# A change to a kernel

A Trainium2 kernel in raw Bass. Each change is traced through the code before it is run; then its result is given, and at the end why.

## The inputs

From the reference program:

~~~python
D_MODEL = 1024
BATCH = 1
SEQ = 512
DEPTH = 1
EPS = 1e-6
N_MOD = 6
CONV_WIDTH = D_MODEL
CONV_KERNEL = 31
MLSTM_HEADS = 4
MLSTM_HEAD_DIM = D_MODEL // MLSTM_HEADS
MLSTM_WIDTH = MLSTM_HEADS * MLSTM_HEAD_DIM
QK_CONV = 4
CHUNK = 64
D_FF = ((8 * D_MODEL + 3 * 256 - 1) // (3 * 256)) * 256
N_GLU = 2 * CONV_WIDTH
N_QK = 2 * MLSTM_WIDTH
N_V = MLSTM_WIDTH
N_O = MLSTM_WIDTH
N_IF = 2 * MLSTM_HEADS
N_MERGE = 2 * D_MODEL
N_IN = N_GLU + N_QK + N_V + N_O + N_IF + N_MERGE
IN_SPLITS = (N_GLU, N_GLU + N_QK, N_GLU + N_QK + N_V, N_GLU + N_QK + N_V + N_O,
             N_GLU + N_QK + N_V + N_O + N_IF)
F_BIAS_OFFSET = N_GLU + N_QK + N_V + N_O + MLSTM_HEADS
DEPTH_2 = 2
N_MIXERS = 3
BLOCK = 128
ROPE_THETA = 500000.0
ROPE_FRAC = 4
NEG_INF = -1e30
A_HEADS = 8
A_QK_DIM = 128
A_ROPE_DIM = A_QK_DIM // ROPE_FRAC
A_NOPE_DIM = A_QK_DIM - A_ROPE_DIM
A_V_DIM = 128
A_KV_RANK = 256
IDX_HEADS = 16
IDX_DIM = 64
TOPK_MAX = 256
B_HEADS = 16
B_KV_HEADS = 4
B_WINDOW = 128
def setup_inputs(seed=0):
    out = dict(first_inputs(seed))
    for name, value in second_inputs(seed + 1).items():
        if name != "x":
            out[name + "_2"] = value
    return out
def setup_inputs(seed=0):
    import zlib
    import numpy as np
    out = dict(_drawn_inputs(seed))
    spreads = {}
    factors = {'conv_dw_b': 5.385,
     'conv_ln_b': 8.0,
     'b_conv_pw': 5.262,
     'qk_conv_b': 8.0,
     'mlstm_norm_g': 3.018,
     'g_mem_2': 8.0,
     'g_final_2': 8.7,
     'a_kv_norm_2': 8.0,
     'b_sinks_2': 30.759,
     'f_conv_b_2': 17.639,
     'g_ffn_2': 8.0}
    for name, (base, spread) in spreads.items():
        noise = np.random.default_rng([zlib.crc32(name.encode()), seed]).standard_normal(out[name].shape)
        drawn = base * np.exp(spread * noise) if base else spread * noise
        out[name] = __import__('jax').numpy.asarray(drawn.astype(out[name].dtype))
    for name, factor in factors.items():
        out[name] = (out[name] * factor).astype(out[name].dtype)
    return out
~~~

## The kernel

This version passes the check below. Parts that the changes do not touch are left out, as marked.

~~~python
from contextlib import ExitStack
import concourse.bass as bass
import concourse.mybir as mybir
import numpy as np
F32 = mybir.dt.float32
F32R = mybir.dt.float32r
I32 = mybir.dt.int32
ACT = mybir.ActivationFunctionType
ALU = mybir.AluOpType
AX = mybir.AxisListType.X
P = 128
T = 512
TB = T // P
D = 1024
DT = D // P
HEADS = 4
# ... lines 17 to 30 left out
SLOT = DT * 2 * P
# ... lines 32 to 40 left out
STAGES = [
    ("glu", 8), ("qk", 8), ("gates", 1), ("v", 4), ("o", 4),
    ("merge_mlstm", 4), ("merge_conv", 4), ("conv_pw", 4), ("mix_out", 4),
    ("a_mem", 2), *ffn_stages(0), ("a_keys", 1), ("a_idx", 4), ("a_kv", 1), ("a_qmem", 1), ("a_q", 4), ("a_uk", 1), ("a_uv", 1),
    ("a_out", 8), *ffn_stages(1),
    ("b_mem", 2), ("b_q", 4), ("b_k", 1), ("b_v", 1), ("b_qmem", 1), ("b_out", 8), *ffn_stages(2),
# ... lines 47 to 49 left out
SPLIT = {"a_uk", "a_uv", "a_out", "b_out", "glu", "qk", "a_q", "a_idx", "a_keys", "a_kv", "a_qmem", "b_q", "b_k", "b_v", "b_qmem", "gates", "v", "o", "merge_mlstm", "merge_conv", "conv_pw", "mix_out"} | {name for k in range(3) for name, _ in ffn_stages(k)}
def job_table():
    first, loaded, split, before, n, count = {}, {}, [], [], 0, [0, 0]
# ... lines 53 to 75 left out
def upper_counts():
# ... lines 77 to 81 left out
    for k in range(3):
# ... lines 83 to 85 left out
        for part, (_, tiles) in enumerate(PARTS):
# ... lines 87 to 89 left out
            for i in range(tiles // 2):
# ... lines 91 to 98 left out
                if i + 1 < tiles // 2:
                    did(k, part, i + 1, "half")
# ... lines 101 to 160 left out
def constants():
# ... lines 162 to 164 left out
    for name, half, heads in (("rot32", 16, 1), ("rot64", 8, 2)):
        m = np.zeros((P, P))
        for h in range(heads):
            for j in range(half):
                m[64 * h + half + j, 64 * h + j] = -1.0
                m[64 * h + j, 64 * h + half + j] = 1.0
# ... lines 171 to 217 left out
    def settle(self, but=0):
# ... lines 219 to 226 left out
def build(nc, io):
    ctx = ExitStack()
    with ctx:
# ... lines 230 to 257 left out
        arena = sb("arena", [P, ARENA])
        taken = [0]
        def region(*shape, at=None):
            if at is not None:
# ... lines 262 to 300 left out
        CONV_AT, QK_AT, V_AT, PROBS_AT = h_lo_at, h_lo_at + DT * T, w_split_at, LATE
# ... lines 302 to 324 left out
        token_plain = [token_halves[n][:, half] for n, half in ((0, 0), (1, 1), (0, 1), (1, 0))]
# ... lines 326 to 353 left out
        key_tiles = region(2, T, at=PROBS_AT)
# ... lines 355 to 361 left out
        kw_heads = k_heads
# ... lines 363 to 372 left out
        def tile(t):
            return q_tiles[:, t, :] if t < 8 else key_tiles[:, KEYS.index(t), :] if t in KEYS else idx_tiles[:, t - 9, :]
# ... lines 375 to 384 left out
        S = {n: sem(n) for n in (
# ... lines 386 to 394 left out
            "gates_scaled ups_scaled act_gate hid_made conv3_in conv3_ready sums_lower rot_ready rot_cos_ready rot_sin_ready rope_ready k_made k_taken "
            "v_made v_taken w_idx_turned w_idx_ready idx_dots relu_ready relu_used raw_ready dup_ready "
# ... lines 397 to 415 left out
        def block_of(k, m, half):
            return slot(FF_PARITY[k], DT, 2 * P)[:, DT // 2 * half:DT // 2 * (half + 1), m * P:(m + 1) * P]
        def pairs(eng, name, first=0, end=None):
            n0 = FIRST[name]
            assert JOBS[name] % 2 == 0
            with eng.Fori(first, JOBS[name] // 2 if end is None else end) as i:
# ... lines 422 to 445 left out
        LATE_TILES = {name: k * DT for k, name in enumerate(("a_mix", "ffn1", "b_mix", "ffn2"))}
        LATE_NO = {name: k for k, name in enumerate(LATE_TILES)}
        AFTER_FFN = ("a_mix", "b_mix", "last")
# ... lines 449 to 469 left out
        def norm_split(act, name, shift=None, first=0, end=DT):
            for c in range(first, end):
# ... lines 472 to 474 left out
                if shift is None:
# ... lines 476 to 479 left out
        def late_gain(name, c):
            if name == "a_mix":
                return modg[:, 0, c:c + 1]
            return col("g_mix", DT + c) if name == "b_mix" else col("g_ffn", c + (DT if name == "ffn2" else 0))
# ... lines 484 to 494 left out
        def late_squares(act, norm, name, j):
# ... lines 496 to 504 left out
            elif j >= 3:
# ... lines 506 to 512 left out
        def late_dve(dve, steps, norm, name, gate=None):
# ... lines 514 to 531 left out
            for j in range(DT):
# ... lines 533 to 536 left out
                if gate is None:
# ... lines 538 to 570 left out
        def norm_dve(dve, steps, name, src, dst, gain, shift=None):
# ... lines 572 to 576 left out
            for c in range(tiles):
                ins = nc.vector.scalar_tensor_tensor(out=dst[:, c, 0:w], in0=src[:, c, 0:w], scalar=gain(c),
                                                     in1=inv, op0=ALU.mult, op1=ALU.mult)
                if shift is not None:
# ... lines 581 to 588 left out
        def norm_dve_split(dve, steps, name, src, gain, shift=None):
# ... lines 590 to 598 left out
            def lower(c):
# ... lines 600 to 603 left out
                if shift is None:
# ... lines 605 to 622 left out
        def mem_groups(k):
            k_mem, v_mem = kv_of_mem[k]
            for t in range(2):
                for b in range(TB):
                    half = lambda e: slice(64 * e, 64 * e + 64)
                    yield dict(b=b, n=2 * MEM, mask=None, scale=0.125, heads=[(e * MEM, MEM) for e in range(2)], out=[part[:, t, :] for part in mem_split],
                               scores=[(MEM, q_mem[half(e), t, b * P:(b + 1) * P], k_mem[half(e), t, :]) for e in range(2)],
                               sums=[(64 * e, 64, [(v_mem[:, m, 64 * (2 * t + e):64 * (2 * t + e + 1)], e * MEM + m * P) for m in range(2)])
                                     for e in range(2)])
        def b_groups():
            for t in range(B_HEADS // 2):
                kv = t // 2
                for b in range(TB):
                    first = max(b - 1, 0)
                    n = (b + 1 - first) * P
                    half = lambda e: slice(64 * e, 64 * e + 64)
                    mask = con("band", 2 * P) if b else con("band", 2 * P)[:, P:]
                    yield dict(b=b, n=2 * n, mask=mask, scale=0.125, heads=[(e * (n + 1), n) for e in range(2)], out=[part[:, t, :] for part in out_split["b_out"]], sink=2 * t,
                               scores=[(n, tile(t)[half(e), b * P:(b + 1) * P], kw_heads[half(e), kv, first * P:(b + 1) * P])
# ... lines 642 to 655 left out
        def dot_before(n):
            earlier = [m for m in range(n) if dot_bank(m) is dot_bank(n)]
# ... lines 658 to 675 left out
        def _(sp):
# ... lines 677 to 727 left out
            for half in range(2):
                sp.dma_start(xT[:, 4 * half:4 * half + 4, :].rearrange("p a b -> p (a b)"),
                             io["x"][:, 4 * T * half:4 * T * (half + 1)]).then_inc(x_first_in[half], 16)
            for c in range(DT):
                sp.dma_start(ada_first[c], io["w_ada_first"][c]).then_inc(ada_first_in[c], 16)
                if c == 0:
                    src, dst, half = first_glu
                    sp.dma_start(dst[:, 0:half], src[:, 0:half]).then_inc(S["half_in"], 16)
                if c == 1:
                    sp.dma_start(dst[:, half:], src[:, half:]).then_inc(weights_in[0], 16)
# ... lines 738 to 748 left out
            load("merge_conv", DT, 2 * P, [(0, 2 * P, cut(w_in, merge0, merge0 + D, 2 * P))])
# ... lines 750 to 789 left out
            for name, lo in (("b_k", D), ("b_v", D + 2 * P), ("b_qmem", D + 4 * P)):
# ... lines 791 to 798 left out
        def _(pe):
# ... lines 800 to 834 left out
            def split_job(p, kc, width, rhs, waits, tiles=2, split=None, between=(), late=None, second=None):
                between = list(between)
                w = [(split or w_split)[p][:, part, 0:kc * width].rearrange("p (c n) -> p c n", n=width) for part in range(2)]
                order = [(m, c) for c in range(kc) for m in range(tiles)] if waits else [(m, c) for m in range(tiles) for c in range(kc)]
                for m, c in order:
                    if waits and m == 0:
                        pe.wait_ge(S[waits[0]], waits[1] + c + 1)
                    if second and (m, c) == (0, kc // 2):
                        pe.wait_ge(*second)
                    for wp, hp in ((0, 0), (0, 1), (1, 0)):
                        last = product_of(banks[2 * p + m], w[wp][:, c, m * P:(m + 1) * P], rhs(c, hp),
                                         c == 0 and wp + hp == 0, c == kc - 1 and wp == 1)
                    if between and (m * kc + c) % 2 == 1:
                        between.pop(0)()
                    if late and (m, c) == (1, 5):
                        late_mean(late)
                assert not between
                last.then_inc(product_done[p], 1)
# ... lines 853 to 905 left out
            def up_part(k, part):
                name = f"ffn{k}_up{part}"
                for i in range(JOBS[name] // 2):
# ... lines 909 to 911 left out
                    elif seven_at(k, part, i):
# ... lines 913 to 1177 left out
            split_job(start_next("merge_conv", 0), DT, 2 * P, h_parts, None)
# ... lines 1179 to 1187 left out
            split_job(start_next("merge_conv", 1), DT, 2 * P, h_parts, None, between=[mean_spread] + [later] * 7)
# ... lines 1189 to 1192 left out
            split_job(start_next("merge_conv", 2), DT, 2 * P, h_parts, None, between=[later] * 3 + [inverse_spread] + [later] * 4)
            split_job(start_next("merge_conv", 3), DT, 2 * P, h_parts, None)
# ... lines 1195 to 1219 left out
            def ffn(k):
                for part, (t0, n) in enumerate(PARTS):
                    up_part(k, part)
                    name, rhs, waits = f"ffn{k}_down{part}", lambda c, half: hid[half][:, c, :], ("hid_ready", 2 + FT * k + t0)
# ... lines 1224 to 1240 left out
            def attend(k, fill, early):
# ... lines 1242 to 1257 left out
                def sums(g):
# ... lines 1259 to 1262 left out
                    elif b == 0 and unit >= 2:
# ... lines 1264 to 1315 left out
            def turn_w_idx():
                pe.wait_ge(S["rope_ready"], 2)
# ... lines 1318 to 1331 left out
            def dots(first, end):
                for k in range(first, end):
                    t, b = DOTS[k]
                    pe.wait_ge(S["rope_ready"], 10 if k >= LATE_DOTS else 2 + t + 1)
                    if k == 0:
                        pe.wait_ge(S["w_idx_ready"], 1)
                    for e in range(2):
                        before = dot_before(2 * k + e)
                        if before is not None:
                            pe.wait_ge(S["relu_used"], before + 1)
                        half = slice(64 * e, 64 * e + 64)
                        nc.tensor.matmul(dot_bank(2 * k + e)[:, 0:(b + 1) * P], tile(9 + t)[half, b * P:(b + 1) * P],
                                         tile(17)[half, 0:(b + 1) * P], start=True, stop=True).then_inc(S["idx_dots"], 1)
# ... lines 1345 to 1385 left out
            for n in range(2 * TB):
                b, half = divmod(n, 2)
                if n == 0:
                    pe.wait_ge(S["relu_used"], (TB - 1) * IDX_HEADS)
                elif n >= 2:
                    pe.wait_ge(S["v_taken"], n - 1)
                for c in range(2):
                    for hp, wp in ((0, 0), (0, 1), (1, 0)):
                        last = product_of(banks[6 + n % 2], kv_split[hp][:, c, b * P:(b + 1) * P],
                                         uv[wp][:, c, half * T:(half + 1) * T], c == 0 and wp + hp == 0, c == 1 and hp == 1)
                last.then_inc(S["v_made"] if n < 2 * TB - 1 else product_done[p], 1)
            pe.wait_ge(S["rope_ready"], 18)
            pe.wait_ge(S["dup_ready"], 16)
# ... lines 1399 to 1403 left out
            late_mean("b_mix")
            late_product("b_q", "b_mix", late=False)
            pe.wait_ge(S["late_root"], LATE_NO["b_mix"] + 1)
# ... lines 1407 to 1420 left out
            p = start_split("b_qmem", 0)
# ... lines 1422 to 1432 left out
            pe.wait_ge(S["dup_ready"], 16 * 5)
            pe.wait_ge(S["rope_ready"], 28)
            b_fill = heads_part("b_out", ahead("b_out"), 2)
            attend(2, b_fill, {0: lambda: mem_queries(2 * DT - 3), 1: lambda: mem_queries(2 * DT - 2), 2: lambda: mem_queries(2 * DT - 1),
                               SUM_LAG: lambda: wait_emptied(pe, "b_qmem")})
# ... lines 1438 to 1458 left out
        def _(act):
# ... lines 1460 to 1476 left out
            def split_job(n):
                p, size = n % 2, SIZE[JOB_STAGE[n]]
                act.wait_ge(weights_in[p], LOADED[n])
                if n >= 2:
                    act.wait_ge(product_done[p], slot_before(n) // 2 + 1)
                nc.scalar.activation(split_of(JOB_STAGE[n], p)[:, 0, 0:size], slot(p, 1, size)[:, 0, :], ACT.Copy).then_inc(hi_ready[p], 1)
# ... lines 1483 to 1489 left out
            def split_ahead(name, take=None, last_first=False):
# ... lines 1491 to 1499 left out
                for i, u, p, use in turn_of(name, turns - 1):
                    n = slot_after(FIRST[name] + 2 * i + u)
                    ahead = n is not None and JOB_SPLIT[n]
# ... lines 1503 to 1577 left out
            def started(name, j):
                n = FIRST[name] + j
                p, use = one(name, j)
                after = slot_after(n)
                if JOB_SPLIT[after]:
                    split_job(after)
                else:
                    act.wait_ge(product_done[p], use + 1)
                return p
# ... lines 1587 to 1674 left out
                    if hd:
                        act.wait_ge(S["var_ready"], hd)
                    nc.scalar.activation(square[:, e, :], banks[2 + e][:], ACT.Square).then_inc(S["dev_square"], 1)
                if hd:
                    act.wait_ge(S["den_ready"], hd)
                nc.scalar.activation(n_squared, banks[6][:, 0:P], ACT.Square).then_inc(S["num_taken"], 1)
            def head_root(hd):
                act.wait_ge(S["var_used"], hd + 1)
                nc.scalar.activation(rstd[:, 0:P], rstd[:, 0:P], ACT.Sqrt).then_inc(S["head_root"], 1)
            for hd in range(HEADS):
                for j in range(TB):
                    act.wait_ge(S["logit_ready"], TB * hd + j + 1)
                    nc.scalar.activation(decay(j), decay(j), ACT.Exp).then_inc(S["decay_ready"], 1)
                take_tile(4 * hd)
                if hd == 0:
                    take_conv(1)
                take_tile(4 * hd + 1)
                take_head(hd)
                take_tile(4 * hd + 2)
                head_root(hd)
                take_tile(4 * hd + 3)
                if hd == 1:
                    take_conv(2)
            take_conv(3)
            act.wait_ge(S["row_sums"], 1)
            nc.scalar.activation(square[:, 0, 0:P], banks[4][:, 0:P], ACT.Copy).then_inc(S["rows_ready"], 1)
            for c in range(DT):
                act.wait_ge(S["ln_dev"], c + 1)
                if c == 0:
                    started("merge_conv", 0)
                    for m in range(2):
# ... lines 1706 to 1713 stand in the diff
            conv_gates(1)
            act.wait_ge(S["row_sums"], 2)
            nc.scalar.activation(square[:, 1, 0:P], banks[5][:, 0:P], ACT.Sqrt, bias=con("eps", 1)).then_inc(S["rows_ready"], 1)
            def activated(c):
                act.wait_ge(S["ln_scaled"], c + 1)
                nc.scalar.activation(conv(c), conv(c), ACT.Silu, bias=col("ln_b", c)).then_inc(S["ln_ready"], 1)
            def conv_upper(c):
                act.wait_ge(S["ln_ready"], c + 1)
                nc.scalar.activation(conv_split[0][:, c, :], conv(c), ACT.Copy).then_inc(S["conv_hi_ready"], 1)
            activated(0)
# ... lines 1724 to 1741 stand in the diff
            for k in range(4):
                act.wait_ge(S["angle_then_sum_ready"], k + 1)
                nc.scalar.activation(trig[:, k, :], trig[:, k, :], ACT.Sin)
            mixed_upper(2)
            p = started("conv_pw", 3)
            act.dma_start(xT[:].rearrange("p a b -> p (a b)"), io["x"]).then_inc(S["x_then_odd_rot_in"], 16)
            for m in range(2):
                act.wait_ge(S["mixed_ready"], 7 + m)
                nc.scalar.activation(halves(mixed_split[0][:, 6 + m, :]), plain(banks[2 * p + m][:]), ACT.Copy).then_inc(S["mixed_hi_ready"], 1)
            act.wait_ge(S["x_then_odd_rot_in"], 16)
            def sum_uppers(k, part, i):
                for e, made in enumerate((1, 3, 4, 4)):
                    act.wait_ge(S["angle_then_sum_ready"], SUMS[k, part, i] + made)
                    nc.scalar.activation(entries[k][e][0][:], entry_sums[k][e], ACT.Copy).then_inc(S["softplus_then_sums_upper"], 1)
            def block_uppers(k, part, i):
                n = FIRST[f"ffn{k}_up{part}"] + 2 * i
                act.wait_ge(weights_in[n % 2], LOADED[n])
                act.wait_ge(product_done[n % 2], slot_before(n) // 2 + 1)
                for e, block in ((4, (0, 0)), (5, (0, 1)), (6, (1, 1))):
                    nc.scalar.activation(entries[k][e][0][:], block_of(k, *block), ACT.Copy).then_inc(S["softplus_then_sums_upper"] if e < 6 else hi_ready[n % 2], 1)
            def first_product(k, part, i):
                act.wait_ge(S["g_turned_then_products"], PRODUCTS[k, part, i] + 1)
                nc.scalar.activation(up_gate[:, 1 - FF_PARITY[k], 0:HALF], banks[6][:, 0:HALF], ACT.Copy).then_inc(S["softplus_then_sums_upper"], 1)
            def token_upper(k, j):
                act.wait_ge(S["angle_then_sum_ready"], SUMS[k] + (3 if j in (2, 0) else 4))
                nc.scalar.activation(token_sums[j][0][:], token_plain[j], ACT.Copy).then_inc(S["softplus_then_sums_upper"], 1)
            def whole_tokens(k):
                for c in range(DT):
                    act.wait_ge(S["late_x"], LATE_TILES[f"ffn{k}"] + c + 1)
                    last = nc.scalar.activation(tokens_of(c), token_rows(xT[:, c, :]), ACT.Copy, scale=late_gain(f"ffn{k}", c))
                    if c % 4 == 3:
                        last.then_inc(S["softplus_then_sums_upper"], 1)
            def split_in_halves(n):
# ... lines 1775 to 1777 left out
                for half, done in ((slice(0, size // 2), S["softplus_then_sums_upper"]), (slice(size // 2, size), hi_ready[p])):
                    nc.scalar.activation(w_split[p][:, 0, half], slot(p, 1, size)[:, 0, half], ACT.Copy).then_inc(done, 1)
            def ffn(k):
# ... lines 1781 to 1836 left out
                        if first_pair:
                            token_upper(k, 1)
                            token_upper(k, 3)
                    if part < LAST:
                        for j in range(JOBS[down]):
                            n = slot_after(FIRST[down] + j)
                            if seven_at(k, part + 1, 0) and n == FIRST[f"ffn{k}_up{part + 1}"]:
                                sum_uppers(k, part + 1, 0)
                                block_uppers(k, part + 1, 0)
                            else:
                                split_job(n)
                if k == 2:
                    take = squares("last")
                    for j in range(DT):
                        if j == 0:
                            split_in_halves(FIRST[down] + 2)
                        elif j + 2 < DT:
                            split_job(FIRST[down] + j + 2)
                        take(j // 2, j % 2, *one(down, j))
                    act.wait_ge(S["square_used"], TILES_BEFORE["last"] + DT)
                    nc.scalar.activation(rstd[:, 0:P], banks[4][:, 0:P], ACT.Sqrt, bias=con("eps", 1)).then_inc(S["root_ready"], 1)
                    for c in range(LAST_POOL):
                        nc.scalar.activation(xT[:, c, :], xT[:, c, :], ACT.Copy, scale=col("g_last", c)).then_inc(S["mixed_ready"], 1)
                    act.wait_ge(S["rows_spread"], SPREADS + 2)
                    nc.scalar.activation(square[:, 0, :], banks[6][:], ACT.Copy).then_inc(S["rows_ready"], 1)
                    for c in range(LAST_POOL):
                        act.wait_ge(S["pool_tiles"], DT + TB - 1 + c + 1)
                        act.dma_start(io["out"].rearrange("(c p) t -> p c t", p=P)[:, c, :], xT[:, c, :]).then_inc(S["out_written"], 16)
                else:
                    late_stage(f"ffn{k}_down{LAST}", AFTER_FFN[k], (2, DT) if k == 0 else (2,))
            def late_stage(name, norm, in_halves=()):
                for j in range(DT):
# ... lines 1869 to 1882 stand in the diff
                out_of_job(name, 1, [(kv_of_mem[k][1][:, m, :], m, P, MEM) for m in range(2)])
            def out_of_job(name, j, parts):
                p, use = one(name, j)
                act.wait_ge(product_done[p], use + 1)
                for dst, m, r, w in parts:
                    last = nc.scalar.activation(dst, banks[2 * p + m][0:r, 0:w] if w < T else plain(banks[2 * p + m][0:r, :]), ACT.Copy)
                last.then_inc(bank_free[p], 1)
            def partner_rows(dst, src):
                for lo in (0, 8):
                    for head in (0, 64):
                        act.dma_start(dst[head + lo:head + lo + 8], src[head + 8 - lo:head + 16 - lo]).then_inc(S["rot_ready"], 16)
            def partner_halves(dst, src, landed):
                for lo in (0, 16):
                    act.dma_start(dst[lo:lo + 16], src[16 - lo:32 - lo]).then_inc(landed, 16)
            split_ahead("mix_out", squares("ffn0", 2), True)
            norm_root(act, "ffn0")
            memory_k("a_mem", 0)
            norm_split(act, "ffn0", lambda c: mod[:, 3 * DT + c:3 * DT + c + 1])
            memory_v("a_mem", 0)
            ffn(0)
            def take_tiles(dst):
                def take(i, u, p, use):
                    act.wait_ge(product_done[p], use + 1)
                    for m in range(2):
                        last = nc.scalar.activation(halves(dst[:, 4 * i + 2 * u + m, :]), plain(banks[2 * p + m][:]), ACT.Copy)
                    last.then_inc(bank_free[p], 1)
                return take
            def attend(k, output):
                g0, groups = GROUPS_BEFORE[k], ATTENTION[k] + ATTENTION[k + 1]
                def exps(g):
                    n = g0 + g
                    heads = groups[g]["heads"]
                    with_sink = 0 if groups[g].get("sink") is None else 1
# ... lines 1916 to 1994 left out
            for j in range(4):
# ... lines 1996 to 2002 left out
                if j < 2:
                    act.wait_ge(S["rot_ready"], 352)
                    act.wait_ge(S["rope_ready"], 10)
                else:
                    act.wait_ge(S["rope_ready"], 10 + 2 * j - 2)
# ... lines 2008 to 2021 left out
            act.dma_start(k_heads[0:32, :, :], tile(8)[0:32, :].rearrange("p (a n) -> p a n", a=1).to_broadcast([32, A_HEADS, T])).then_inc(S["dup_ready"], 16)
            p, use = one("a_uv", 0)
            for n in range(2 * TB):
                b, half = divmod(n, 2)
                if n < 2 * TB - 1:
                    act.wait_ge(S["v_made"], n + 1)
                else:
                    act.wait_ge(product_done[p], use + 1)
                nc.scalar.activation(halves(v_heads[:, b, half * T:(half + 1) * T]), plain(banks[6 + n % 2][:]),
                                     ACT.Copy).then_inc(S["v_taken"] if n < 2 * TB - 1 else bank_free[p], 1)
            attend(0, "a_out")
            late_stage("a_out", "ffn1")
            if 1 in SEVEN:
                whole_tokens(1)
            late_root_act(act, "ffn1")
            ffn(1)
            memory_k("b_mem", 1)
            memory_v("b_mem", 1)
            late_root_act(act, "b_mix")
            nc.scalar.activation(small[:, 125:126], con("zero", 1), ACT.Exp)
            for j in range(4):
                split_job(slot_after(FIRST["b_q"] + j))
                p, use = one("b_q", j)
                act.wait_ge(product_done[p], use + 1)
                for m in range(2):
                    last = nc.scalar.activation(halves(q_tiles[:, 2 * j + m, :]), plain(banks[2 * p + m][:]), ACT.Copy)
                last.then_inc(bank_free[p], 1)
                act.wait_ge(bank_free[p], use + 2)
                act.wait_ge(S["rot_sin_ready"], 18 + 2 * j)
                act.wait_ge(S["rope_ready"], 18)
                partner_rows(rot_sin, q_tiles[:, 2 * j:2 * j + 2, :])
            act.wait_ge(S["late_cols"], 1)
            nc.scalar.activation(small[:, 104:104 + TB], banks[4][:, 0:TB], ACT.Copy).then_inc(S["late_cols_taken"], 1)
            out_of_job("b_k", 0, [(halves(tile(KEYS[m])), m, P, T) for m in range(2)])
            p, use = one("b_k", 0)
            act.wait_ge(bank_free[p], use + 2)
            act.wait_ge(S["rot_sin_ready"], 18 + 8)
            partner_rows(rot_sin, key_tiles)
            split_job(slot_after(FIRST["b_k"]))
# ... lines 2061 to 2074 stand in the diff
                whole_tokens(2)
            late_root_act(act, "ffn2")
            ffn(2)
        @block.vector
        def _(dve):
            steps = Steps(dve, dve_steps)
            nc.vector.memset(rstd[:], 1.0).then_inc(S["start_ready"], 1)
            nc.vector.memset(banks[3][:], 0.0).then_inc(S["start_ready"], 1)
            dve.wait_ge(S["cons_in"], 16)
            def gains(scale, g):
                nc.vector.scalar_tensor_tensor(out=modg[:, 1, :], in0=scale, scalar=1.0,
                                               in1=cols[:, COL[g]:COL[g] + DT], op0=ALU.add, op1=ALU.mult).then_inc(S["modg_ready"], 1)
                dve.wait_ge(S["modg_ready"], 1)
            dve.wait_ge(S["cols_in"], 16)
            qk_w = cols[:, COL["qk_w"]:COL["qk_w"] + 16 * QW].rearrange("p (a b) -> p a b", b=QW)
            steps.did(nc.vector.tensor_tensor(qk_bb[:], qk_w[:, :, QW - 1], cols[:, COL["b_qk"]:COL["b_qk"] + 16], ALU.mult))
            steps.settle()
            steps.did(nc.vector.tensor_tensor(qk_bb[:], qk_bb[:], cols[:, COL["qk_b"]:COL["qk_b"] + 16], ALU.add))
            sinks = cols[:, COL["sinks"]:COL["sinks"] + B_HEADS]
            steps.did(nc.vector.tensor_scalar(sinks, sinks, -1.0, None, ALU.mult))
            scale_bias = small[:, 96:96 + DT]
            steps.did(nc.vector.tensor_scalar(scale_bias, cols[:, COL["b_ada"] + DT:COL["b_ada"] + 2 * DT], 1.0, None, ALU.add))
            for c in range(1, DT, 2):
                if c % 4 == 1:
                    dve.wait_ge(x_first_in[c // 4], 16)
                if c >= 2:
                    dve.wait_ge(S["square_used"], c - 1)
                nc.vector.tensor_tensor(square[:, 1, :], xT[:, c, :], xT[:, c, :], ALU.mult).then_inc(S["mix_square1"], 1)
            dve.wait_ge(S["root_ready"], 1)
            nc.vector.reciprocal(rstd[:, 0:P], rstd[:, 0:P]).then_inc(S["rows_inverse"], 1)
            def first_lower(c):
                dve.wait_ge(S["norm_hi"], c + 1)
# ... lines 2107 to 2253 left out
            def inverse_of_root(hd):
                dve.wait_ge(S["head_root"], hd + 1)
                nc.vector.reciprocal(rstd[:, 0:P], rstd[:, 0:P]).then_inc(S["rows_inverse"], 1)
            def normalise(hd):
                dve.wait_ge(S["rows_spread"], hd + 2)
                for e in range(2):
                    out = qk[:, 2 * hd + e, QW - 1:]
                    nc.vector.scalar_tensor_tensor(out=out, in0=out, scalar=col("mlstm_g", 2 * hd + e), in1=banks[7][:],
                                                   op0=ALU.mult, op1=ALU.mult).then_inc(S["hm_ready"], 1)
            def gate_tile(k):
                if k < 8:
                    return
                p, use = one("merge_mlstm", k % 8 // 2)
                dve.wait_ge(S["gate_sig"], k - 7)
                gate = o_gate[:, k - 8, :]
                nc.vector.tensor_tensor(halves(gate), halves(gate), plain(banks[k % 2][:]), ALU.mult).then_inc(S["tile_free"], 1)
                if k % 2:
                    dve.wait_ge(S["tile_free"], k + 1)
                    dve.sem_inc(bank_free[p], 1)
            def head_taps(hd, part):
                first = sum(CONV_TAPS) + sum(map(sum, CONV_HEADS[:hd])) + sum(CONV_HEADS[hd][:part])
                conv_taps(first, first + CONV_HEADS[hd][part])
            for hd in range(HEADS):
                logits(hd)
                head_taps(hd, 0)
                if hd:
                    normalise(hd - 1)
                gate_tile(4 * hd)
                head_weights(hd)
                head_taps(hd, 1)
                gate_tile(4 * hd + 1)
                head_taps(hd, 2)
                denominator(hd)
# ... lines 2287 to 2294 stand in the diff
            for c in range(DT):
                nc.vector.tensor_tensor(conv(c), conv(c), banks[4][:], ALU.subtract).then_inc(S["ln_dev"], 1)
            dve.wait_ge(S["rows_ready"], 2)
            nc.vector.reciprocal(square[:, 1, 0:P], square[:, 1, 0:P]).then_inc(S["rows_inverse"], 1)
            dve.wait_ge(S["rows_spread"], HEADS + 3)
            dve.wait_ge(S["ln_dev"], DT)
            for c in range(DT):
                nc.vector.scalar_tensor_tensor(out=conv(c), in0=conv(c), scalar=col("ln_g", c), in1=banks[6][:],
                                               op0=ALU.mult, op1=ALU.mult).then_inc(S["ln_scaled"], 1)
            for c in range(DT):
                dve.wait_ge(S["conv_hi_ready"], c + 1)
                nc.vector.tensor_tensor(conv_split[1][:, c, :], conv(c), conv_split[0][:, c, :].bitcast(F32),
                                        ALU.subtract).then_inc(S["conv_lo_ready"], 1)
            dve.wait_ge(S["pos_in"], 16)
            pos, turns = banks[7][:], banks[4][:]
            steps.did(nc.vector.tensor_copy(pos, pos_int))
            steps.settle()
            for k in range(4):
                width, quarter = "32" if k < 2 else "64", 0.25 if k % 2 == 0 else 0.0
                steps.did(nc.vector.tensor_scalar(ang, pos, con("inv" + width, 1), None, ALU.mult))
                steps.did(nc.vector.tensor_scalar(turns, pos, con("turn" + width, 1), quarter, ALU.mult, ALU.add))
                steps.settle()
                steps.did(nc.vector.tensor_scalar(turns, turns, ROUND, ROUND, ALU.add, ALU.subtract))
                for part in (TWO_PI_HI, TWO_PI_MID, TWO_PI_LO):
                    steps.settle()
                    steps.did(nc.vector.scalar_tensor_tensor(out=turns if part == TWO_PI_LO else ang, in0=turns, scalar=-part, in1=ang,
                                                             op0=ALU.mult, op1=ALU.add))
                steps.settle()
                if k % 2 == 0:
                    steps.did(nc.vector.tensor_scalar(turns, turns, np.pi / 2, None, ALU.add))
                    steps.settle()
# ... lines 2326 to 2355 left out
            def residual(name, tiles, gate=None, norm=None):
                def turn(i, u, p, use):
                    dve.wait_ge(product_done[p], use + 1)
                    for m in range(tiles):
                        t = tiles * (2 * i + u) + m
                        if gate is None:
# ... lines 2362 to 2367 left out
                if norm is None:
# ... lines 2369 to 2482 left out
            def down_sums(k, part, gate=None):
                name = f"ffn{k}_down{part}"
                for j in range(JOBS[name]):
                    p, use = one(name, j)
                    dve.wait_ge(product_done[p], use + 1)
                    for m in range(2):
                        t = 2 * j + m
                        src = plain(banks[2 * p + m][:])
                        if gate is None:
# ... lines 2492 to 2531 left out
            def turned(n, t, rows, slot, table, out, landed):
# ... lines 2533 to 2535 left out
                nc.vector.tensor_tensor(tile(t)[0:rows, :], tile(t)[0:rows, :], out[0:rows, :], ALU.add).then_inc(S["rope_ready"], 1)
# ... lines 2537 to 2552 left out
            def turned_tiles(j):
                for m in range(2):
                    dve.wait_ge(S["rope_ready"], 2 + 2 * j + m)
# ... lines 2556 to 2602 left out
            def attend(k, early=None):
                g0, groups = GROUPS_BEFORE[k], ATTENTION[k] + ATTENTION[k + 1]
                def logits(g):
# ... lines 2606 to 2611 left out
                    if sink is not None:
                        columns = probs[:, n % RING, 0:w + 2].rearrange("p (e k) -> p e k", e=2)[:, :, w // 2:]
                        nc.vector.tensor_copy(columns, cols[:, COL["sinks"] + sink:COL["sinks"] + sink + 2].rearrange("p (e k) -> p e k", k=1))
                    for e, (lo, keys) in enumerate(grp["heads"]):
                        src, out = score_bank(n, e)[:, 0:keys], probs[:, n % RING, lo:lo + keys]
                        mask, op = (grp["mask"], ALU.add) if grp["mask"] is not None else (con("zero", 1).to_broadcast([P, keys]), ALU.add)
# ... lines 2618 to 2620 left out
                def lowest(g):
                    n, sink = g0 + g, groups[g].get("sink")
                    if sink is None:
# ... lines 2624 to 2656 left out
            def ffn(k):
# ... lines 2658 to 2678 left out
                if k == 1:
                    late_dve(dve, steps, "b_mix", f"ffn1_down{LAST}")
# ... lines 2681 to 2716 left out
            late_root_dve(dve, steps, "b_mix")
# ... lines 2718 to 2720 left out
            for k, t in enumerate((*range(8), *KEYS)):
# ... lines 2722 to 2726 left out
                nc.vector.tensor_tensor(tile(t), turned, rot_cos[:, n % 2, :], ALU.add).then_inc(S["rope_ready"], 1)
            attend(2, {LAG: lambda: scaled_job("b_qmem", 0, [(q_mem[:, m, :], m, P) for m in range(2)])})
# ... lines 2729 to 2741 left out
        def _(pool):
# ... lines 2743 to 2751 left out
            def split_weights(*names, first=0):
                for name in names:
# ... lines 2754 to 2756 left out
                    elif JOBS[name] > 2:
# ... lines 2758 to 2777 left out
            def lower_job_in_halves(n, first):
                p, size = n % 2, SIZE[JOB_STAGE[n]]
                for half, ready, done in ((slice(0, size // 2), (S["softplus_then_sums_upper"], UPPER[first]), S["sums_lower"]),
                                          (slice(size // 2, size), (hi_ready[p], SPLITS_BEFORE[n] + 1), lo_ready[p])):
                    pool.wait_ge(*ready)
                    nc.gpsimd.tensor_tensor(w_split[p][:, 1, half], slot(p, 1, size)[:, 0, half], w_split[p][:, 0, half].bitcast(F32),
                                            ALU.subtract).then_inc(done, 1)
            def lower_in_halves(k, part, i):
                n = FIRST[f"ffn{k}_up{part}"] + 2 * i + 1
                p, half = n % 2, SLOT // 2
                raw = slot(p, 1, SLOT)[:, 0, :]
                pool.wait_ge(S["softplus_then_sums_upper"], UPPER[k, part, i, "half"])
                nc.gpsimd.tensor_tensor(w_split[p][:, 1, 0:half], raw[:, 0:half], w_split[p][:, 0, 0:half].bitcast(F32), ALU.subtract)
                pool.wait_ge(hi_ready[p], SPLITS_BEFORE[n] + 1)
                nc.gpsimd.tensor_tensor(w_split[p][:, 1, half:], raw[:, half:], w_split[p][:, 0, half:].bitcast(F32),
# ... lines 2793 to 2799 left out
            def ffn(k):
                for part, (_, tiles) in enumerate(PARTS):
                    for i in range(tiles // 2):
                        if seven_at(k, part, i):
                            entry_lowers(k, part, i)
                        else:
                            lower_job(f"ffn{k}_up{part}", 2 * i)
# ... lines 2807 to 2811 left out
                        else:
                            lower_job(f"ffn{k}_up{part}", 1)
# ... lines 2814 to 2819 left out
                    for j in range(JOBS[down]):
                        if j == 2:
                            lower_job_in_halves(FIRST[down] + 2, (k, "down_half"))
                        else:
                            lower_job(down, j)
            def lower_job(name, j, pieces=1):
                n = FIRST[name] + j
                lower_weights(name, n % 2, SPLITS_BEFORE[n], pieces)
            def lower_halves(name, j, nth):
                p, size = one(name, j)[0], SIZE[name]
                pool.wait_ge(S["half_upper"], nth)
                half = size // 2
                raw = slot(p, 1, size)[:, 0, :]
                nc.gpsimd.tensor_tensor(w_split[p][:, 1, 0:half], raw[:, 0:half], w_split[p][:, 0, 0:half].bitcast(F32),
                                        ALU.subtract).then_inc(S["half_lower"], 1)
                pool.wait_ge(hi_ready[p], SPLITS_BEFORE[FIRST[name] + j] + 1)
                nc.gpsimd.tensor_tensor(w_split[p][:, 1, half:size], raw[:, half:size], w_split[p][:, 0, half:size].bitcast(F32),
# ... lines 2837 to 2867 left out
            for j in range(2, 8):
                lower_job("glu", j)
            for j in range(7):
                lower_job("qk", j)
# ... lines 2872 to 2874 left out
            lower_job("qk", 7)
            lower_job("gates", 0)
            lower_halves("v", 0, 1)
            for j in range(1, 4):
                lower_job("v", j)
            for j in range(4):
                lower_job("o", j)
# ... lines 2882 to 2885 left out
            for j in range(4):
                lower_job("merge_mlstm", j)
            for j in range(2):
                lower_job("merge_conv", j)
# ... lines 2890 to 2892 left out
            for j in range(2, 4):
                lower_job("merge_conv", j)
            for j in range(4):
                lower_job("conv_pw", j)
            for j in range(4):
                lower_job("mix_out", j)
# ... lines 2899 to 2901 left out
            lower_job("a_idx", 0)
# ... lines 2903 to 2905 left out
            for j in range(1, 4):
                lower_job("a_idx", j)
            lower_job("a_kv", 0)
            def rope(tiles, table, rows, done):
                for k, t in enumerate(tiles):
                    n = done + k
                    if n >= 2:
                        pool.wait_ge(S["rope_ready"], n - 1)
# ... lines 2914 to 2918 left out
            lower_job("a_qmem", 0)
            lower_job("a_q", 0)
# ... lines 2921 to 2926 left out
            lower_job("a_q", 1, 4)
# ... lines 2928 to 2935 left out
            def turned_queries(pair):
                for t in (2 * pair, 2 * pair + 1):
                    n = 10 + t
                    pool.wait_ge(S["rot_cos_ready"], t + 1)
                    pool.wait_ge(S["rot_sin_ready"], n + 1)
                    nc.gpsimd.tensor_tensor(tile(t)[0:32, :], tile(t)[0:32, :], rot_q(pair)[0:32, t % 2, :], ALU.add).then_inc(S["rope_ready"], 1)
            lower_job("a_q", 2)
            p, use = one("a_uk", 0)
            pool.wait_ge(lo_ready[p], SPLITS_BEFORE[FIRST["a_uk"]])
            nc.gpsimd.memset(slot(p, 2, D).rearrange("p c (h n) -> p c h n", n=P)[:, :, :, 0:32], 0.0).then_inc(S["slot_zeroed"], 1)
            scaled_queries(0)
            lower_job("a_q", 3)
            turned_queries(0)
            scaled_queries(1)
            lower_job("a_uk", 0)
            turned_queries(1)
            scaled_queries(2)
            lower_job("a_uv", 0)
            turned_queries(2)
            scaled_queries(3)
            turned_queries(3)
            lower_job("a_out", ahead("a_out"), 4)
            lower_job("a_out", 1 - ahead("a_out"), 4)
            split_weights("a_out", first=1)
            ffn(1)
            for j in range(3):
                lower_job("b_q", j)
            pool.wait_ge(S["q_tables"], 4)
            def scaled_pair(j):
                emptied("b_q", j)
                rope((2 * j, 2 * j + 1), 2, P, 18 + 2 * j)
            scaled_pair(0)
            lower_job("b_q", 3)
            scaled_pair(1)
            lower_job("b_k", 0)
# ... lines 2971 to 2979 stand in the diff
            ffn(2)
            pool.wait_ge(S["rows_ready"], 4)
            for c in range(LAST_POOL):
                pool.wait_ge(S["mixed_ready"], DT + c + 1)
                nc.gpsimd.tensor_tensor(xT[:, c, :], xT[:, c, :], square[:, 0, :], ALU.mult).then_inc(S["pool_tiles"], 1)
def kernel(**inputs):
    import concourse.bacc as bacc
    from concourse.bass_utils import run_bass_kernel_spmd
    a = {k: np.ascontiguousarray(v) for k, v in inputs.items()}
    tiles = lambda v: v.reshape(-1, P).T
    b_in = a["b_in"][0]
    gates0 = 6 * D
    merge0 = gates0 + 2 * HEADS
    four = lambda v: np.pad(v.reshape(HEADS, 1), ((0, P - HEADS), (0, 0)))
    by_tap = lambda w: w.reshape(w.shape[0], -1, P).transpose(2, 1, 0).reshape(P, -1)
    parts = {
        "b_ada": tiles(a["b_ada"]), "c": tiles(a["c"]), "norm_mix_g": tiles(a["norm_mix_g"]), "b_glu": tiles(b_in[:2 * D]),
        "b_qk": tiles(b_in[2 * D:4 * D]), "b_o": tiles(b_in[5 * D:6 * D]), "b_merge": tiles(b_in[merge0:]),
        "dw_w": by_tap(a["conv_dw_w"][0]), "dw_b": tiles(a["conv_dw_b"]), "ln_g": tiles(a["conv_ln_g"]), "ln_b": tiles(a["conv_ln_b"]),
        "b_pw": tiles(a["b_conv_pw"]), "qk_w": by_tap(a["qk_conv_w"][0]), "qk_b": tiles(a["qk_conv_b"]),
        "mlstm_g": tiles(a["mlstm_norm_g"]), "spare": np.zeros((P, 24), np.float32), "norm_ffn_g": tiles(a["norm_ffn_g"]), "final_g": tiles(a["final_norm_g"]),
        "g_mix": tiles(a["g_mix_2"]), "g_ffn": tiles(a["g_ffn_2"]), "g_mem": tiles(a["g_mem_2"]), "g_last": tiles(a["g_final_2"]),
        "kv_g": tiles(a["a_kv_norm_2"]),
        "fconv_w": np.concatenate([by_tap(w) for w in a["f_conv_w_2"]], axis=1), "fconv_b": tiles(a["f_conv_b_2"]),
        "sinks": np.broadcast_to(a["b_sinks_2"][0], (P, B_HEADS)),
        "b_if": np.concatenate([four(b_in[gates0:gates0 + HEADS])[0:32], four(b_in[gates0 + HEADS:merge0])[0:96]], axis=0),
    }
    columns = np.concatenate([parts[name] for name, _ in COLUMNS], axis=1)
    assert columns.shape == (P, NCOL)
    by_rows = lambda w: w.reshape(DT, P, -1).transpose(1, 0, 2)
    w_ada, w_in = a["w_ada"][0], a["w_in"][0]
    shift_scale = by_rows(w_ada[:, 0:2 * D]).reshape(P, DT, 2, DT, P).transpose(3, 0, 1, 2, 4)
# ... lines 3012 to 3027 left out
~~~

## The check

Each version is built for the chip and then run in the instruction-level simulator with its race detector on. The run must end, and the outputs must be finite and agree with the reference within bounds. A version can fail by a data race, a semaphore race, a deadlock, NaN or inf, wrong values, a read of memory that it has not written, or a refusal by the build. The simulator fills memory that was never written with NaN and refuses most reads of bytes that still belong to an earlier tile.

## Change 1, to the kernel above

~~~diff
--- before.py
+++ after.py
@@ -1706,8 +1706,9 @@
                         last = nc.scalar.activation(halves(conv_gate[:, m, :]), plain(banks[2 * one("merge_conv", 0)[0] + m][:]), ACT.Sigmoid, bias=col("b_merge", m))
                     last.then_inc(bank_free[one("merge_conv", 0)[0]], 1)
                 nc.scalar.activation(xT[:, c, :], conv(c), ACT.Square).then_inc(S["ln_square"], 1)
-            def conv_gates(j):
-                p = started("merge_conv", j)
+            def conv_gates(j, p=None):
+                if p is None:
+                    p = started("merge_conv", j)
                 for m in range(2):
                     last = nc.scalar.activation(halves(conv_gate[:, 2 * j + m, :]), plain(banks[2 * p + m][:]), ACT.Sigmoid, bias=col("b_merge", 2 * j + m))
                 last.then_inc(bank_free[p], 1)
@@ -1724,18 +1725,20 @@
             for c in range(1, DT):
                 activated(c)
                 conv_upper(c - 1)
+                if c == DT // 2 + 1:
+                    third = started("merge_conv", 2)
             conv_upper(DT - 1)
-            conv_gates(2)
+            conv_gates(2, third)
             conv_gates(3)
             def mixed_upper(j):
                 p = started("conv_pw", j)
                 for m in range(2):
                     act.wait_ge(S["mixed_ready"], 2 * j + m + 1)
                     nc.scalar.activation(halves(mixed_split[0][:, 2 * j + m, :]), plain(banks[2 * p + m][:]), ACT.Copy).then_inc(S["mixed_hi_ready"], 1)
-            mixed_upper(0)
             act.wait_ge(S["mem_in"], 16)
             act.wait_ge(S["pool_tiles"], DT)
             nc.scalar.activation(mem_squares, memT.rearrange("p a b -> p (a b)"), ACT.Square).then_inc(S["mem_square"], 1)
+            mixed_upper(0)
             mixed_upper(1)
             act.wait_ge(S["row_sums"], 3)
             nc.scalar.activation(square[:, 0, 0:MEM // 4], banks[5][:, 0:MEM // 4], ACT.Sqrt, bias=con("eps", 1)).then_inc(S["rows_ready"], 1)
@@ -1869,14 +1872,17 @@
                     n = slot_after(FIRST[name] + j)
                     if j == 0:
                         nc.scalar.activation(small[:, 118 + LATE_NO[norm]:119 + LATE_NO[norm]], con("eps", 1), ACT.Sqrt)
+                    behind = norm == "b_mix" and j == DT - 2
                     if j + 2 in in_halves:
                         split_in_halves(n)
-                    elif j < DT - 1:
+                    elif j < DT - 1 and not behind:
                         split_job(n)
                     late_upper(act, norm, name, j)
                     if j == DT - 1:
                         split_job(n)
                     late_squares(act, norm, name, j)
+                    if behind:
+                        split_job(n)
             def memory_k(name, k):
                 out_of_job(name, 0, [(kv_of_mem[k][0][:, m, :], m, P, MEM) for m in range(2)])
             def memory_v(name, k):
@@ -2061,14 +2067,14 @@
             p, use = one("b_v", 0)
             act.wait_ge(S["late_cols_taken"], 1)
             act.wait_ge(product_done[p], use + 1)
+            act.wait_ge(S["rope_ready"], 28)
+            for head in (0, 64):
+                for half in (0, 64):
+                    act.dma_start(kw_heads[half:half + 64, head // 64:4:2, :], key_tiles[head:head + 64, :, :]).then_inc(S["dup_ready"], 16)
             for b in range(TB):
                 last = nc.scalar.activation(halves(v_groups[:, b, :]), plain(banks[2 * p + b // 2][:, (b % 2) * 2 * P:(b % 2 + 1) * 2 * P]), ACT.Copy,
                                             scale=small[:, 104 + b:105 + b])
             last.then_inc(bank_free[p], 1)
-            act.wait_ge(S["rope_ready"], 28)
-            for head in (0, 64):
-                for half in (0, 64):
-                    act.dma_start(kw_heads[half:half + 64, head // 64:4:2, :], key_tiles[head:head + 64, :, :]).then_inc(S["dup_ready"], 16)
             attend(2, "b_out")
             late_stage("b_out", "ffn2")
             if 2 in SEVEN:
@@ -2287,8 +2293,11 @@
                 head_taps(hd, 3)
                 square_of_root(hd)
                 gate_tile(4 * hd + 2)
+                if hd == HEADS - 1:
+                    inverse_of_root(hd)
                 head_taps(hd, 4)
-                inverse_of_root(hd)
+                if hd < HEADS - 1:
+                    inverse_of_root(hd)
                 gate_tile(4 * hd + 3)
             normalise(HEADS - 1)
             dve.wait_ge(S["rows_spread"], HEADS + 2)
@@ -2971,9 +2980,9 @@
             scaled_pair(2)
             lower_job("b_v", 0)
             scaled_pair(3)
-            lower_job("b_qmem", 0)
             emptied("b_k", 0)
             rope(KEYS, 2, P, 26)
+            lower_job("b_qmem", 0)
             lower_job("b_out", ahead("b_out"), 4)
             lower_job("b_out", 1 - ahead("b_out"), 4)
             split_weights("b_out", first=1)
~~~

### Trace

1. Inventory.
 - ACT: `conv_gates` takes an optional `p`.
 - ACT: `started("merge_conv", 2)` moves into the `activated`/`conv_upper` loop at c == 5. Touches `product_done`, `hi_ready`, and the conv_pw 0 upper in `w_split`.
 - ACT: `mixed_upper(0)` moves behind the `mem_squares` activation. Touches `mem_square`, `mixed_hi_ready`, `hi_ready`.
 - ACT `late_stage`: for b_mix, j = 6, `split_job(n)` follows `late_upper` and `late_squares`.
 - ACT: the wait for `rope_ready` 28 and four `kw_heads` DMAs (`dup_ready`) precede the `v_groups` copies out of the b_v banks.
 - DVE: for hd = 3, `inverse_of_root` precedes `head_taps(3, 4)`. Touches `rstd`, `rows_inverse`.
 - Pool: `lower_job("b_qmem", 0)` moves behind `rope(KEYS, 2, P, 26)`.

2. `conv_gates(1)` passes no `p`, so it calls `started` as before. `conv_gates(2, third)` skips it, and `third` was assigned at c = 5, inside `range(1, 8)`. A parity value of 0 is not None, so the test is right. `conv_gates(3)` starts job 3 itself. Each job is started once.

3. Can `started("merge_conv", 2)` at c = 5 wait for something ACT does later? It splits `slot_after` of job 2, the conv_pw job of that parity, after `product_done` of job 2.
 - PE runs job 2 with `between=[later] * 3 + [inverse_spread] + [later] * 4`.
 - `activated(0)` already needs `ln_scaled` 1. DVE gives that only after `rows_spread` HEADS + 3, which `inverse_spread` produces.
 - So by c = 5 the job has passed its middle. Its Pool lower, and the omitted Pool lines before that lower, are past too.
 - The banks of job 0 were released in the `ln_dev` loop.
 - `later` and the SP waits are in omitted lines. The printed remainder of the job, matmuls on loaded weights and `h_parts`, asks nothing of `activated(5..7)`.
 No cycle in what is printed.

4. Is the early write of conv_pw 0's upper safe? `act.wait_ge(product_done[p], slot_before(n) // 2 + 1)` puts it behind the last PE read of that `w_split` half. Per parity the `hi_ready` order stays: merge_conv 2 (split by start of job 0), conv_pw 0 (start of job 2). The other parity gets merge_conv 3, then conv_pw 1. Pool counts by `SPLITS_BEFORE` still match. The banks of job 2 keep their data until `conv_gates(2, third)` increments `bank_free`. ACT issues these reads after a real wait on the product.

5. `mixed_upper(0)` after the mem squares: does the mem wait need conv_pw 0's start? The squares wait on `mem_in` and `pool_tiles` DT. The SP lines for `mem_in` and the Pool lines for `pool_tiles` are omitted. Splits already issued are conv_pw 0 (step 3) and conv_pw 1 (`conv_gates(3)`). The split now delayed is conv_pw 2, behind the mem wait. A cycle would need the mem load queued behind a load that needs conv_pw 2 lowered; nothing printed shows that.

6. The same hunk for overlap. Writing `mem_squares` used to follow completion of conv_pw 0, which implied all `conv_lo_ready` steps. That protection is gone. Where `mem_squares` lies is omitted. Its explicit guard is `pool_tiles` DT, and `conv_gates(3)` still puts it after merge_conv's last product. The old order had finished only two of eight mixed tiles and one of four conv_pw jobs, so it never protected `conv_split` or the remaining mixed inputs. An overlap with the fp32 `conv` tiles would be exposed, since DVE may still subtract from them. This stays a residual risk, not a shown fault. On the semaphore side, `mem_square` has its single increment, and `rows_ready` 3 still comes after `mixed_upper(1)`.

7. `late_stage` with b_mix. At j = 6 the job order was split, upper, squares. Now it is upper, squares, split. At j = 7 the split still follows `late_upper`. The two splits have opposite parities and j = 6 still precedes j = 7, so `hi_ready` counts hold. Could `late_squares` at j = 6 wait for PE work that needs the delayed split? PE runs down job 7 on a split made at j = 5. The norm's sum on PE is `late_mean("b_mix")`, called before `late_product("b_q", "b_mix", late=False)`. So it is not inside a b_q job as the `late` branch of `split_job` would have it. The body of `late_squares` is omitted, but the printed order places no b_q product ahead of that sum. For ffn1, ffn2 and a_mix, `behind` is false.

8. `kw_heads` DMAs before the b_v copies: can `rope_ready` 28 depend on the b_v banks?
 - It needs Pool `rope(KEYS, 2, P, 26)` and the DVE adds.
 - Pool needs `emptied("b_k", 0)`, released by ACT's earlier `out_of_job("b_k", ...)`.
 - `partner_rows(rot_sin, key_tiles)` was issued earlier by ACT.
 - b_v's product was already awaited.
 - PE's b_qmem takes b_k's parity, and its bank release was earlier.
 No edge returns to the b_v release. Counts: one earlier DMA (16) plus four gives 80, equal to PE's `16 * 5`.

9. Did the old order make `dup_ready` 80 a proof that `v_groups` was complete? Issue of a DMA behind an ACTIVATE is not completion. The code itself waits `bank_free[p], use + 2` before `partner_rows` for its own copies. So PE could not soundly have taken `dup_ready` as proof of the copies; its own wait on b_v's bank lies, if anywhere, in omitted lines 1422 to 1432. DMA data: `key_tiles` are final at `rope_ready` 28 (18 + 10 adds). The destinations are disjoint by half and by `head // 64:4:2`. The b_qmem product could run beside these DMAs before as well.

10. Pool reorder. `rope(KEYS...)` waits `rope_ready` 25 for n = 26, reached by the query adds. It needs nothing from b_qmem. b_qmem's upper was made by `split_job(slot_after(FIRST["b_k"]))`, before ACT's wait for 28. Its lower follows the rope and PE's b_qmem gets it later. DVE's `scaled_job("b_qmem", ...)` is inside `attend(2)`, after the key adds. No cycle, and `lo_ready` order per parity is unchanged: b_qmem still precedes both b_out lowers.

11. DVE, hd = 3. `inverse_of_root(3)` waits `head_root` 4. ACT gives it after `take_tile(14)` and `var_used` 4. `gate_tile(14)` just before has waited `gate_sig` 7, so that tile was taken. `square_of_root(3)` also precedes. Nothing in ACT between them needs `head_taps(3, 4)`; `take_conv(3)` is after `head_root`. PE may now spread into `banks[7]` during those taps. For hd = 0 to 2 the spread already overlaps the next `head_taps(hd, 0)`, since `normalise` comes after them, so the taps do not hold that bank. `gate_tile(15)` reads `banks[1]`. The `rstd` handoff is `head_root` in, `rows_inverse` out, with its count order intact.

12. Weighing. Every moved wait whose feed is printed is fed by work that precedes it, and semaphore totals are unchanged. The riskiest new access is the earlier `mem_squares` write, held by `act.wait_ge(S["pool_tiles"], DT)` and the merge_conv waits; its placement is unseen. Next is the early wait for `rope_ready` 28, closed by `emptied("b_k", 0)` being met earlier on ACT. Forecast: it passes, with a data race from the omitted layout as the main alternative.

Verdict before the run: it passes the check (chance of passing: 79 in 100).

### Result

The version passed the check. It also gave the right result on a Trainium2 chip.

## Why change 1 passed

A near version failed with a data race:

~~~text
RaceCondition: Single-core race (core 0)
WRITE(arena) without proper synchronization with prior op READ(w_split1_52) which is PE instruction #7996, but this WRITE is only synchronized with PE instructions through #7921. The current op is SDMA packets on HWDGE queue of Activation (qActDynamicHW) engines 0,1,2,3,4,5,6,7,8,9,10,11,12,13,14,15 (#61 on engine 0).
Prior Instruction I-9907 :  PE Matmult out=[dt.float32@bank3_set+256:[[512, 128], [1, 256]]] in=[dt.float32r@w_split1_52_set:[[4096, 128], [1, 128], [128, 2]], dt.float32r@h_lo_50_set+384:[[4096, 128], [1, 128]]] start_tensor_calc=False stop_tensor_calc=False tile_size=(128, 128) tile_position=(0, 0) 
[cut]
~~~

From that version to this one:

~~~diff
--- before.py
+++ after.py
@@ -2065,11 +2065,11 @@
             partner_rows(rot_sin, key_tiles)
             split_job(slot_after(FIRST["b_k"]))
+            p, use = one("b_v", 0)
+            act.wait_ge(S["late_cols_taken"], 1)
+            act.wait_ge(product_done[p], use + 1)
             act.wait_ge(S["rope_ready"], 28)
             for head in (0, 64):
                 for half in (0, 64):
                     act.dma_start(kw_heads[half:half + 64, head // 64:4:2, :], key_tiles[head:head + 64, :, :]).then_inc(S["dup_ready"], 16)
-            p, use = one("b_v", 0)
-            act.wait_ge(S["late_cols_taken"], 1)
-            act.wait_ge(product_done[p], use + 1)
             for b in range(TB):
                 last = nc.scalar.activation(halves(v_groups[:, b, :]), plain(banks[2 * p + b // 2][:, (b % 2) * 2 * P:(b % 2 + 1) * 2 * P]), ACT.Copy,
~~~

The place that could most easily have broken is the `kw_heads` copies moved ahead of the `v_groups` activations. `kw_heads = k_heads` is a view whose placement is not printed; the near version's message shows the write to `arena` meeting PE's read of `w_split1_52`, so the destination of those copies, the only DMAs that the two versions order differently, shares bytes with that weight buffer.

The message gives the reader: a PE matmul into bank 3 with a 256-wide moving operand from `w_split1_52` and a stationary operand from `h_lo_50`. That shape fits the b_v product, whose results ACT reads as `banks[2 * p + b // 2]` in pieces of `2 * P` columns. The ACT-queue DMA was ordered only after PE instructions through #7921, while the read is #7996.

The two versions differ only in where `act.wait_ge(product_done[p], use + 1)` for b_v, with its `late_cols_taken` companion, stands. In the near version it came after the four `act.dma_start(kw_heads...)` lines; `rope_ready` 28 says nothing about b_v's matmuls. Here it stands before them, and the sequencer does not issue a DMA until that wait is met, so the last b_v matmul is complete. The `v_groups` activations never gave that protection; the wait did, and it kept its place ahead of the DMAs.

The trace in hindsight. The forecast was right, but the deciding hazard was not reached. Step 8 names the guard only in passing, "b_v's product was already awaited", and uses it against a deadlock. Step 9 checks `key_tiles` and disjoint destinations, not what else lives under `kw_heads`. Step 12 says "Next is the early wait for `rope_ready` 28, closed by `emptied("b_k", 0)`": that answers only a deadlock, and its choice of `mem_squares` as the riskiest new access passes over the `kw_heads` write. The demonstrated danger there is the overwrite, closed by `product_done` of b_v. Steps 3, 5, 6, 7 and 9 lean on left-out lines; the pass settles in the simulator the doubts of 5 and 6 about a cycle and about `mem_squares`, and the chip run gave the right result.

To carry over. When a DMA is moved earlier past waits and compute on its issuing engine, check which waits still precede it and whether its destination shares arena bytes with an operand that a running matmul reads, not only whether its source is ready.
